# A change to a kernel

A Trainium2 kernel in Tile. Each change is traced through the code before it is run; then its result is given, and at the end why.

## The inputs

From the reference program:

~~~python
D_MODEL = 1024
BATCH = 1
SEQ = 2048
DEPTH = 1
SWA_HEAD_DIM = 64
SWA_HEADS = (D_MODEL // 2) // SWA_HEAD_DIM
SWA_WIDTH = SWA_HEADS * SWA_HEAD_DIM
SWA_PATTERNS = ((128, 1), (512, 4), (2048, 16))
SWA_ROT_DIM = SWA_HEAD_DIM // 4
MLA_NOPE_DIM = 128
MLA_ROPE_DIM = 64
MLA_V_DIM = 128
MLA_QK_DIM = MLA_NOPE_DIM + MLA_ROPE_DIM
MLA_HEADS = (D_MODEL // 2) // MLA_V_DIM
MLA_WIDTH = MLA_HEADS * MLA_V_DIM
MLA_Q_RANK = D_MODEL // 4
MLA_KV_RANK = D_MODEL // 8
Q_BLOCK = 128
MIX_WIDTH = SWA_WIDTH + MLA_WIDTH
IN_SPLITS = (SWA_WIDTH, 2 * SWA_WIDTH, 3 * SWA_WIDTH,
             3 * SWA_WIDTH + MLA_Q_RANK,
             3 * SWA_WIDTH + MLA_Q_RANK + MLA_KV_RANK)
IN_WIDTH = 3 * SWA_WIDTH + MLA_Q_RANK + MLA_KV_RANK + MLA_ROPE_DIM
D_FF = 2816
CONV_WIDTH = 3
ROPE_THETA = 500000.0
LN_EPS = 1e-5
RMS_EPS = 1e-6
NEG_INF = -1e30
DEEPNORM_ALPHA = (2.0 * DEPTH) ** 0.25
DEEPNORM_BETA = (8.0 * DEPTH) ** -0.25
~~~

The reference program's inputs, by name, type and shape:

~~~text
x: float32 [1, 2048, 1024]
positions: int32 [1, 2048]
ln_emb_g: float32 [1024]
ln_emb_b: float32 [1024]
w_in: float32 [1, 1024, 1984]
q_norm_g: float32 [1, 256]
w_uq: float32 [1, 256, 768]
kv_norm_g: float32 [1, 128]
w_ukv: float32 [1, 128, 1024]
out_norm_g: float32 [1, 1024]
w_o: float32 [1, 1024, 1024]
ln1_g: float32 [1, 1024]
ln1_b: float32 [1, 1024]
w_up: float32 [1, 1024, 5632]
conv_w: float32 [1, 3, 5632]
conv_b: float32 [1, 5632]
w_down: float32 [1, 2816, 1024]
ln2_g: float32 [1, 1024]
ln2_b: float32 [1, 1024]
~~~

## The kernel

This version passes the check below. Parts that the changes do not touch are left out, as marked.

~~~python
import math
from contextlib import ExitStack, nullcontext
import numpy as np
import concourse.bass as bass
import concourse.tile as tile
from concourse import mybir
from concourse.masks import make_identity
from concourse._compat import with_exitstack
F32 = mybir.dt.float32
F32R = mybir.dt.float32r
I32 = mybir.dt.int32
AF = mybir.ActivationFunctionType
ALU = mybir.AluOpType
AX = mybir.AxisListType
PSUM = bass.MemoryType.PSUM
DRAM = bass.MemoryType.DRAM
P = 128
S = 2048
D = 1024
NT = S // P
SWA_H = 8
MLA_H = 4
D_FF = 2816
NF = D_FF // P
ALPHA = 2.0 ** 0.25
LN_EPS = 1e-5
RMS_EPS = 1e-6
NEG = -1e30
THETA = 500000.0
class Ctx:
    pass
def bc(ap, n):
    return ap.unsqueeze(1).to_broadcast([ap.shape[0], n, ap.shape[1]])
def rstd(nc, pool, var, eps, scale, n, tag):
    u = pool.tile([P, n], F32, name=f"{tag}_u")
    y = pool.tile([P, n], F32, name=f"{tag}_y")
    t = pool.tile([P, n], F32, name=f"{tag}_t")
    nc.vector.tensor_scalar(u, var, scale, eps, ALU.mult, ALU.add)
    nc.scalar.activation(t, u, AF.Sqrt)
    nc.vector.reciprocal(y, t)
    nc.vector.tensor_tensor(t, y, y, ALU.mult)
    nc.vector.scalar_tensor_tensor(t, t, -0.5, u, ALU.mult, ALU.mult)
    nc.vector.scalar_tensor_tensor(y, t, 1.5, y, ALU.add, ALU.mult)
    return y
def split(eng, hi, lo, src):
    eng.tensor_scalar(hi, src, 1.0, 0.0, ALU.mult, ALU.add)
    eng.tensor_tensor(lo, src, hi.bitcast(F32), ALU.subtract)
def mm3(nc, out, a, b, start, stop):
    nc.tensor.matmul(out, a[0], b[0], start=start, stop=False)
    nc.tensor.matmul(out, a[0], b[1], start=False, stop=False)
    nc.tensor.matmul(out, a[1], b[0], start=False, stop=stop)
def rope_tables(tc, g, positions, pool, psum):
    nc = tc.nc
    cos = pool.tile([P, NT, 32], F32, name="cos")
    sin = pool.tile([P, NT, 32], F32, name="sin")
    with tc.tile_pool(name="rt", bufs=1, reuse_waits="tile") as rt:
        posi = rt.tile([NT, P], I32, name="posi")
        nc.sync.dma_start(posi, positions[0].rearrange("(T t) -> T t", T=NT))
        posf = rt.tile([NT, P], F32, name="posf")
        nc.vector.tensor_copy(posf, posi)
        pos = rt.tile([P, NT], F32, name="pos")
        pps = psum.tile([P, 512], F32, name="ptr")
        nc.tensor.transpose(pps[:, :NT], posf, g.ident[:NT, :NT])
        nc.vector.tensor_copy(pos, pps[:, :NT])
        inv = np.power(np.float32(THETA), -np.arange(32, dtype=np.float32) * np.float32(2.0 / 64))
        ang = rt.tile([P, NT, 32], F32, name="ang")
        for i in range(32):
            nc.vector.tensor_scalar(ang[:, :, i:i + 1], pos.unsqueeze(2), float(inv[i]), 0.0, ALU.mult, ALU.add)
        k = rt.tile([P, NT, 32], F32, name="k")
        magic = 1.5 * 2.0 ** 23
        nc.vector.tensor_scalar(k, ang, 1.0 / (2 * math.pi), magic, ALU.mult, ALU.add)
        nc.vector.tensor_scalar(k, k, -magic, 1.0, ALU.add, ALU.mult)
        c1 = 6.28125
        rest = 2 * math.pi - c1
        c2 = math.floor(rest * 2 ** 17) / 2 ** 17
        c3 = 2 * math.pi - c1 - c2
        for c in (c1, c2, c3):
            nc.vector.scalar_tensor_tensor(ang, k, -c, ang, ALU.mult, ALU.add)
        nc.vector.tensor_scalar(ang, ang, 2 * math.pi, -2 * math.pi, ALU.min, ALU.max)
        s2 = rt.tile([P, NT, 32], F32, name="s2")
        s4 = rt.tile([P, NT, 32], F32, name="s4")
        nc.scalar.activation(s2, ang, AF.Sin, scale=0.5)
        nc.scalar.activation(s4, ang, AF.Sin, scale=0.25)
        nc.vector.tensor_tensor(cos, s2, s2, ALU.mult)
        nc.vector.tensor_scalar(cos, cos, -2.0, 1.0, ALU.mult, ALU.add)
        nc.vector.tensor_tensor(s4, s4, s4, ALU.mult)
        nc.vector.tensor_scalar(s4, s4, -4.0, 2.0, ALU.mult, ALU.add)
        nc.vector.tensor_tensor(sin, s2, s4, ALU.mult)
    g.cos, g.sin = cos, sin
def rope(eng, pool, outs, x, cos, sin, n, half, tag):
    a = pool.tile([P, n, 2, half], F32, name=f"{tag}_a")
    b = pool.tile([P, n, 2, half], F32, name=f"{tag}_b")
    xv = x.rearrange("p n (t h) -> p n t h", t=2)
    for t in range(2):
        eng.tensor_tensor(a[:, :, t, :], xv[:, :, t, :], bc(cos, n), ALU.mult)
        eng.tensor_tensor(b[:, :, t, :], xv[:, :, 1 - t, :], bc(sin, n), ALU.mult)
    for o in outs:
        ov = o.rearrange("p n (t h) -> p n t h", t=2)
        eng.tensor_tensor(ov[:, :, 0, :], a[:, :, 0, :], b[:, :, 0, :], ALU.subtract)
        eng.tensor_tensor(ov[:, :, 1, :], a[:, :, 1, :], b[:, :, 1, :], ALU.add)
def phase_in(tc, g):
    nc = tc.nc
    x_v = g.x[0].rearrange("(T p) c -> T p c", p=P)
    GW = (512, 512, 512, 448)
    with ExitStack() as ctx:
        wp = ctx.enter_context(tc.tile_pool(name="in_w", bufs=1, reuse_waits="tile"))
        xp = ctx.enter_context(tc.tile_pool(name="in_x", bufs=2, reuse_waits="tile"))
        xt = ctx.enter_context(tc.tile_pool(name="in_xt", bufs=2, reuse_waits="tile"))
        pt = ctx.enter_context(tc.tile_pool(name="in_pt", bufs=3, space=PSUM, reuse_waits="tile"))
        sm = ctx.enter_context(tc.tile_pool(name="in_sm", bufs=3, reuse_waits="tile"))
        pm = ctx.enter_context(tc.tile_pool(name="in_pm", bufs=5, space=PSUM, reuse_waits="tile"))
        whi, wlo = [], []
        for j, w in enumerate(GW):
            whi.append(wp.tile([P, 8, w], F32R, name=f"whi{j}"))
            wlo.append(wp.tile([P, 8, w], F32R, name=f"wlo{j}"))
        w_v = g.w_in[0].rearrange("(k p) c -> p k c", p=P)
        gb = wp.tile([P, D], F32, name="emb_g")
        bb = wp.tile([P, D], F32, name="emb_b")
        def room(i, dtype, n):
            return g.mw.tile([P, 1536 if i < 2 else 1024], dtype, name=f"m{i}")[:, :n]
        def load_mla(i):
            raw = xp.tile([P, D], F32, name="xs")
            n = 768 if i < 2 else D
            nc.sync.dma_start(raw[:, :n], g.w_uq[0, P * i:P * i + P] if i < 2 else g.w_ukv[0])
            if i == 0:
                g.uq = [room(k, F32R, 1536).rearrange("p (k c) -> p k c", k=2) for k in range(2)]
                g.ukv = [room(k, F32R, D) for k in (2, 3)]
                g.gains = g.tab.tile([P, 3], F32, name="gq")
                nc.sync.dma_start(g.gains[:, 0:2], g.q_norm_g[0].rearrange("(k p) -> p k", p=P))
                nc.sync.dma_start(g.gains[:, 2:3], g.kv_norm_g[0].rearrange("(k p) -> p k", p=P))
            hi, lo = [w[:, i] for w in g.uq] if i < 2 else g.ukv
            nc.scalar.copy(hi, raw[:, :n])
            nc.gpsimd.tensor_tensor(lo, raw[:, :n], hi.bitcast(F32), ALU.subtract)
        def load_w(j, part):
            raw = room(part, F32, 1024).rearrange("p (k c) -> p k c", k=2)
            ks = slice(2 * part, 2 * part + 2)
            nc.sync.dma_start(raw[:, :, :GW[j]], w_v[:, ks, 512 * j:512 * j + GW[j]])
            hi, lo = whi[j][:, ks, :], wlo[j][:, ks, :]
            nc.scalar.copy(hi, raw[:, :, :GW[j]])
            (nc.gpsimd if part % 2 else nc.vector).tensor_tensor(lo, raw[:, :, :GW[j]], hi.bitcast(F32), ALU.subtract)
        def load_x(T):
            xs = xp.tile([P, D], F32, name="xs")
            nc.sync.dma_start(xs, x_v[T])
            return xs
        def norm(T, xs):
            st6 = sm.tile([P, 2, 6], F32, name="bn6")
            mv = sm.tile([P, 2], F32, name="bnmv")
            for i in range(2):
                nc.vector.bn_stats(st6[:, i, :], xs[:, 512 * i:512 * i + 512])
            nc.vector.bn_aggr(mv, st6)
            r = rstd(nc, sm, mv[:, 1:2], LN_EPS, 1.0, 1, "emb")
            nmr = sm.tile([P, 1], F32, name="nmr")
            nc.vector.scalar_tensor_tensor(nmr, mv[:, 0:1], -1.0, r, ALU.mult, ALU.mult)
            nc.scalar.activation(xs, xs, AF.Identity, bias=nmr, scale=r)
            nc.vector.tensor_tensor(xs, xs, gb, ALU.mult)
            (nc.vector if T < 3 else nc.gpsimd).tensor_tensor(xs, xs, bb, ALU.add)
            nc.scalar.dma_start(g.x0d[T], xs)
            hi = xt.tile([P, 8, P], F32R, name="xhi")
            lo = xt.tile([P, 8, P], F32R, name="xlo")
            for b in range(2):
                ps = pt.tile([P, 512], F32, name="ptr")
                for k in range(4):
                    nc.tensor.transpose(ps[:, P * k:P * k + P], xs[:, 512 * b + P * k:512 * b + P * k + P], g.ident)
                h = hi[:, 4 * b:4 * b + 4, :].rearrange("p k c -> p (k c)")
                l = lo[:, 4 * b:4 * b + 4, :].rearrange("p k c -> p (k c)")
                nc.scalar.copy(h, ps)
                nc.vector.tensor_tensor(l, ps, h.bitcast(F32), ALU.subtract)
            return hi, lo
        def product(T, j, xT):
            w = GW[j]
            ps = pm.tile([P, 512], F32, name="pmm")
            for part in range(4):
                for n, (a, b) in enumerate(((0, whi), (1, whi), (0, wlo))):
                    for k in (2 * part, 2 * part + 1):
                        nc.tensor.matmul(ps[:, :w], xT[a][:, k, :], b[j][:, k, :],
                                         start=(n == 0 and k == 0), stop=(n == 2 and k == 7))
            if j < 2:
                qk = op.tile([P, 8, 2, 64], F32, name="qk", bufs=2)
                pv = ps.rearrange("p (n d) -> p n d", n=8)
                for t in range(2):
                    nc.scalar.copy(qk[:, :, t, 16:64], pv[:, :, 16:64])
                nc.scalar.copy(qk[:, :, 0, 0:16], pv[:, :, 0:16])
                v = qk[:, :, 0, 0:16]
                rope(nc.vector, sm, [v, qk[:, :, 1, 0:16]], v, g.cos[:, T, ::4], g.sin[:, T, ::4], 8, 8, "rq")
                nc.scalar.dma_start(g.qkd[j, P * T:P * T + P], qk.rearrange("p n t d -> p (n t d)"))
            elif j == 2:
                v = op.tile([P, 8, 2, 64], F32R, name="vv")
                pv = ps.rearrange("p (n d) -> p n d", n=8)
                nc.scalar.copy(v[:, :, 0, :], pv)
                nc.vector.tensor_tensor(v[:, :, 1, :], pv, v[:, :, 0, :].bitcast(F32), ALU.subtract)
                nc.scalar.dma_start(g.vd[256 + P * T:256 + P * T + P, :], v.rearrange("p n t d -> p (n t d)").bitcast(F32))
            else:
                c = op.tile([P, 512], F32, name="cc")
                junk = op.tile([P, 256], F32, name="junk", bufs=1)
                ss = sm.tile([P, 2], F32, name="css")
                nc.scalar.activation(junk, ps[:, 0:256], AF.Square, accum_out=ss[:, 0:1])
                nc.scalar.activation(junk[:, 0:128], ps[:, 256:384], AF.Square, accum_out=ss[:, 1:2])
                nc.vector.tensor_scalar(ss[:, 1:2], ss[:, 1:2], 2.0, 0.0, ALU.mult, ALU.add)
                r = rstd(nc, sm, ss, RMS_EPS, 1.0 / 256, 2, "cr")
                nc.vector.tensor_scalar(c[:, 0:256], ps[:, 0:256], r[:, 0:1], 0.0, ALU.mult, ALU.add)
                nc.vector.tensor_scalar(c[:, 256:384], ps[:, 256:384], r[:, 1:2], 0.0, ALU.mult, ALU.add)
                nc.scalar.copy(c[:, 384:448], ps[:, 384:448])
                v = c[:, 384:448].unsqueeze(1)
                rope(nc.gpsimd if T < NT - 1 else nc.vector, sm, [v, c[:, 448:512].unsqueeze(1)], v, g.cos[:, T], g.sin[:, T], 1, 32, "rk")
                nc.scalar.dma_start(g.cd[T], c)
        xs = [load_x(0)]
        load_w(0, 0)
        nc.sync.dma_start(gb, g.ln_emb_g.unsqueeze(0).to_broadcast([P, D]))
        load_w(0, 1)
        nc.sync.dma_start(bb, g.ln_emb_b.unsqueeze(0).to_broadcast([P, D]))
        xs.append(load_x(1))
        load_w(0, 2)
        load_w(0, 3)
        W = 2
        xT = {T: norm(T, xs[T] if T < 2 else load_x(T)) for T in range(W)}
        rope_tables(tc, g, g.positions, g.tab, pt)
        op = ctx.enter_context(tc.tile_pool(name="in_o", bufs=2, reuse_waits="tile"))
        for j in range(4):
            if j:
                for part in range(4):
                    load_w(j, part)
            for T in range(W):
                product(T, j, xT[T])
        for T in range(W, NT):
            t = norm(T, load_x(T))
            for j in (0, 1, 2, 3) if T < NT - 1 else (3, 0, 1, 2):
                product(T, j, t)
            if 6 <= T < 9:
                load_mla(T - 6)
            if T == W + 2:
                zero = xp.tile([P, D], F32, name="xs")
# ... lines 232 to 234 left out
def mla_prologue(tc, g, ps_t, ps_s):
    nc = tc.nc
    with ExitStack() as ctx:
        def pool(name, bufs, **kw):
            return ctx.enter_context(tc.tile_pool(name="mp_" + name, bufs=bufs, reuse_waits="tile", **kw))
        wp = pool("w", 1)
        op = pool("o", 2)
        uq, ukv, gq = g.uq, g.ukv, g.gains
        for G in range(4):
            cs = slice(512 * G, 512 * G + 512)
            ct = [op.tile([P, 2, 512], F32, name="ct", bufs=3) for _ in range(2)]
            for i in range(2):
                nc.sync.dma_start(ct[i], g.cd[4 * G + 2 * i:4 * G + 2 * i + 2].rearrange("T p c -> p T c"))
            cq = [op.tile([P, 2, 512], F32R, name=f"cq{i}", bufs=1) for i in range(2)]
            ckv = [op.tile([P, 512], F32R, name=f"ckv{i}", bufs=1) for i in range(2)]
            for k in (2, 3, 0, 1):
                ps = ps_t.tile([P, 512], F32, name="pst")
# ... lines 252 to 257 left out
                else:
                    kr = op.tile([P, 512], F32, name="kn", bufs=4)
# ... lines 260 to 262 left out
            for h in range(MLA_H):
                ps = ps_s.tile([P, 512], F32, name="pss")
                mm3(nc, ps, [u[:, 256 * h:256 * h + P] for u in ukv], ckv, True, True)
                kn = op.tile([P, 512], F32, name="kn", bufs=4)
# ... lines 267 to 269 left out
            vo = op.tile([P, 4, 4, P], F32, name="vo", bufs=1)
            for t in range(4):
                ts_ = slice(P * t, P * t + P)
                ps = ps_s.tile([P, 4, P], F32, name="pss")
# ... lines 274 to 280 left out
            for t in range(4):
                T = 4 * G + t
                ps = ps_s.tile([P, 512], F32, name="pss")
# ... lines 284 to 288 left out
                qs = op.tile([P, 4, 64], F32, name="qs")
                nc.scalar.copy(qs.rearrange("p h c -> p (h c)"), ps[:, :256])
                qd = op.tile([P, 4, 2, 64], F32, name=f"qd{t}", bufs=1)
# ... lines 292 to 295 left out
            for h in range(MLA_H):
                qo = op.tile([P, 2, 2, 256], F32, name="qo", bufs=4)
                ps = ps_s.tile([P, 512], F32, name="pss")
# ... lines 299 to 301 left out
                ps = ps_t.tile([P, 512], F32, name="pst")
# ... lines 303 to 307 left out
def mla_core(tc, g, ps_s, ps_t, ps_o):
    nc = tc.nc
    scale = (128 + 64) ** -0.5
    with ExitStack() as ctx:
        yield from _mla_core(tc, g, ctx, ps_s, ps_t, ps_o, scale)
def _mla_core(tc, g, ctx, ps_s, ps_t, ps_o, scale):
    nc = tc.nc
    def pool(name, bufs):
        return ctx.enter_context(tc.tile_pool(name="mc_" + name, bufs=bufs, reuse_waits="tile"))
# ... lines 317 to 323 left out
    sm = pool("sm", 5)
    zero = cp.tile([P, 1], F32, name="zero1")
    nc.gpsimd.memset(zero, 0.0)
    def load_split(names, pool_, src):
        raw = rp.tile([P, 512], F32, name="raw")
        nc.sync.dma_start(raw, src)
        t = [pool_.tile([P, 512], F32R, name=n) for n in names]
        split(nc.gpsimd, t[0], t[1], raw)
        return t
    def load_first(names, pool_, src):
        out = []
        for b in range(2):
            raw = pp.tile([P, 1024], F32, name="p")
            nc.sync.dma_start(raw, src[:, 1024 * b:1024 * b + 1024])
            for c in range(2):
                hi, lo = [pool_.tile([P, 512], F32R, name=f"{names}{n}{2 * b + c}") for n in "hl"]
                r = raw[:, 512 * c:512 * c + 512]
                nc.scalar.copy(hi, r)
                (nc.vector if c else nc.gpsimd).tensor_tensor(lo, r, hi.bitcast(F32), ALU.subtract)
                out.append((hi, lo))
        return out
    def load_kv(h, names, src):
        if h == 0:
            return load_first(names, kp, src[0])
        return [load_split((f"{names}h{c}", f"{names}l{c}"), kp, src[h, :, 512 * c:512 * c + 512]) for c in range(4)]
    def load_q(h, pr):
        q = qp.tile([P, 3, 256], F32R, name="q")
        raw = rp.tile([P, 512], F32, name="raw")
        nc.sync.dma_start(raw, g.qd[h, pr])
        split(nc.gpsimd, q[:, 0, :], q[:, 1, :], raw[:, 0:256])
        nc.gpsimd.tensor_scalar(q[:, 2, :], raw[:, 256:512], 1.0, 0.0, ALU.mult, ALU.add)
        nc.gpsimd.tensor_tensor(q[64:128, 2, :], raw[64:128, 256:512], q[64:128, 2, :].bitcast(F32), ALU.subtract)
        return q
    def scores(q, b, kn):
        p = [pp.tile([P, 1024], F32, name="p") for _ in range(2)]
        mx = sm.tile([P, 4], F32, name="mx", bufs=3)
        nb = sm.tile([P, 1], F32, name="nb", bufs=3)
        den = sm.tile([P, 2], F32, name="den")
        bs = slice(P * b, P * b + P)
        for c in range(4):
            passes = ((q[:, 0, bs], kn[c][0]), (q[:, 0, bs], kn[c][1]), (q[:, 1, bs], kn[c][0]),
                      (q[:, 2, bs], kst[c][0]), (q[:, 2, bs], kst[c][1]))
            ps = ps_s.tile([P, 512], F32, name="pss")
# ... lines 367 to 376 left out
    def weigh(po, v, c, hi, lo):
        for t in range(2):
            kt = 2 * c + t
            vs = [a[:, P * (kt % 4):P * (kt % 4) + P] for a in v[kt // 4]]
            mm3(nc, po[:, :256], vs, [a[:, 256 * t:256 * t + 256] for a in (hi, lo)], kt == 0, kt == NT - 1)
    def values(parts, v, po, cs, late):
        for c in cs:
            ps = ps_t.tile([P, 512], F32, name="pst")
# ... lines 385 to 389 left out
            hi = pth.tile([P, 512], F32R, name="pt_hi")
            lo = pth.tile([P, 512], F32R, name="pt_lo")
# ... lines 392 to 401 left out
    def finish(h, blk, parts, po):
        ot = op.tile([P, 256], F32, name="ot", bufs=1)
        nc.scalar.copy(ot, po[:, :256])
        ps = ps_t.tile([P, 512], F32, name="pst")
        for i in range(2):
            nc.tensor.transpose(ps[:, P * i:P * i + P], ot[:, P * i:P * i + P], g.ident)
        o = op.tile([P, 2, P], F32, name="ob", bufs=1)
        for i in range(2):
            den = parts[i][1]
            r = sm.tile([P, 1], F32, name="rden", bufs=2)
# ... lines 412 to 421 left out
    for h in range(MLA_H):
        kn = load_kv(h, "kn", g.knd)
        v = None
        for pr in range(8):
            q = load_q(h, pr) if h + pr else first
            parts = []
            for i in range(2):
                parts.append(scores(q, i, kn))
                yield
                if pend is not None:
                    if i == 0:
                        po = ps_o.tile([P, 512], F32, name="pso")
# ... lines 434 to 440 left out
    po = ps_o.tile([P, 512], F32, name="pso")
    yield from values(pend[2], pend[3], po, range(8), late)
    finish(*pend[:3], po)
def swa_masks(tc, pool):
    nc = tc.nc
    masks = {}
    m = pool.tile([P, 256], F32, name="mask_mid")
    nc.gpsimd.memset(m, 0.0)
    for sign in (1, -1):
        nc.gpsimd.affine_select(m, m, pattern=[[sign, 256]], base=64 - sign * 64, channel_multiplier=-sign,
                                compare_op=ALU.is_ge, fill=NEG)
    masks["mid"] = m
    masks["all"] = m[:, 64:192]
    return masks
def swa(tc, g, ps_t, ps_o):
    nc = tc.nc
    scale = 64 ** -0.5
    with ExitStack() as ctx:
        def pool(name, bufs, **kw):
            return ctx.enter_context(tc.tile_pool(name="sw_" + name, bufs=bufs, side="right", reuse_waits="tile", **kw))
        cp = pool("c", 1)
        masks = swa_masks(tc, cp)
        two = cp.tile([P, 64], F32, name="two")
# ... lines 464 to 469 left out
        wp = pool("w", 2)
        op = pool("o", 1)
        st = pool("st", 2)
        def prep(h):
            qs = [sp.tile([P, S], F32R, name=n) for n in ("qhh", "qll")]
            ks = sp.tile([P, S + 512], F32R, name="kst")
            for a in (0, 256 + S):
                nc.gpsimd.memset(ks[:, a:a + 256].bitcast(F32), 0.0)
            for j in range(2):
                for c in range(4):
                    raw = ring().bitcast(F32)[:, :512].rearrange("p (t c) -> p t c", t=4)
                    nc.sync.dma_start(raw, g.qkd[j, 512 * c:512 * c + 512, P * h:P * h + P].rearrange("(T p) c -> p T c", p=P))
                    ps = ps_t.tile([P, 512], F32, name="pst")
# ... lines 483 to 494 left out
        def load_v(h, pat, gi):
            cs = slice(P * h, P * h + P)
            v = vp.tile([P, 5, P], F32R, name="v")
# ... lines 498 to 507 left out
        def ring():
            return lp.tile([P, 640], F32R, name="raw")
        def gather(pat, gi, qs, ks):
            out = []
            if pat == 2:
# ... lines 513 to 522 left out
            return out, ks
        def operands(pat, gi, blk, qs, ks):
            if pat == 1:
                b = 4 * gi + blk
                side = "first" if b == 0 else "last" if b == 15 else "mid"
                return [q[:, P * b:P * b + P] for q in qs], ks[:, 192 + P * b:448 + P * b], side
            if pat == 2:
                side = "first" if blk == 0 else "last" if blk == 3 else "mid"
                return [q[:, blk] for q in qs], ks[:, P * blk:P * blk + 256], side
            r = 4 * gi + blk
            return [q[:, blk] for q in qs], ks[:, 256 + r:256 + S:16], "all"
        def scores(pat, gi, qs, ks, mx):
            n = 256 if pat < 3 else P
            per = 512 // n
            sc = scp.tile([P, 4, n], F32, name=f"sc{n}", bufs=8 if pat < 3 else 4)
            if pat > 1:
                qs, ks = gather(pat, gi, qs, ks)
            for bank in range(4 // per):
                ps = ps_t.tile([P, per, n], F32, name="pst")
# ... lines 542 to 559 left out
        def numerators(sc, nb, den):
            for blk in range(4):
                nc.scalar.activation(sc[:, blk, :], sc[:, blk, :], AF.Exp, bias=nb[:, blk:blk + 1], scale=scale,
                                     accum_out=den[:, blk:blk + 1])
        def flip(pat, p):
            slots = 8 if pat < 3 else 4
            th = wp.tile([P, 8, P], F32R, name="th")
            tl = wp.tile([P, 8, P], F32R, name="tl")
            for bank in range(slots // 4):
                ps = ps_t.tile([P, 4, P], F32, name="pst")
# ... lines 570 to 578 left out
        def values(pat, gi, th, tl, v, o):
            po = ps_o.tile([P, 4, P], F32, name="pso")
# ... lines 581 to 593 left out
        def rows_of(t, n):
            ps = ps_t.tile([P, 512], F32, name="pst")
            nc.tensor.transpose(ps[:n, :P], t, g.ident)
            r = st.tile([32, P], F32, name="rows", bufs=1)[:16]
            nc.vector.tensor_copy(r[:n], ps[:n, :P])
            return r
        def columns_of(r, n, name):
            ps = ps_t.tile([P, 512], F32, name="pst")
            nc.tensor.transpose(ps[:, :n], r[:n], g.ident[:n, :n])
            t = st.tile([P, n], F32, name=name)
            nc.vector.tensor_copy(t, ps[:, :n])
            return t
        spread = "(b p q) -> p b q"
        def maxima_out(h, mx):
            nc.sync.dma_start(g.std[h, 1].rearrange(spread, b=4, q=4), mx[1].rearrange("p (b q) -> p b q", q=4))
            r = rows_of(mx[0], NT)
            nc.sync.dma_start(g.std[h, 0].rearrange("(T p) -> T p", p=P), r)
        def maxima_in(h, mx):
            t = st.tile([P, 2, 16], F32, name="m12")
            nc.sync.dma_start(t, g.std[h, 0:2].rearrange("j (p r) -> p j r", r=16))
            nb = st.tile([P, 16], F32, name="nb3")
            nc.vector.tensor_tensor(nb, t[:, 0], t[:, 1], ALU.max)
            nc.vector.tensor_tensor(nb, nb, mx[2], ALU.max)
            nc.vector.tensor_scalar(nb, nb, -scale, 0.0, ALU.mult, ALU.add)
            nc.sync.dma_start(g.std[h, 2].rearrange("(p r) -> p r", r=16), nb)
            return nb
        def biases(h):
            nb2 = st.tile([P, 16], F32, name="nb2")
            nc.sync.dma_start(nb2.rearrange("p (b q) -> p b q", q=4), g.std[h, 2].rearrange(spread, b=4, q=4))
            r = st.tile([32, P], F32, name="rows", bufs=1)[:16]
            nc.sync.dma_start(r, g.std[h, 2].rearrange("(T p) -> T p", p=P))
            return columns_of(r, NT, "nb1"), nb2
        def sums_out(h, den):
            nc.sync.dma_start(g.std[h, 3].rearrange(spread, b=4, q=4), den[1].rearrange("p (b q) -> p b q", q=4))
            nc.sync.dma_start(g.std[h, 4].rearrange("(p r) -> p r", r=16), den[2])
        def combine(h, o, den):
            r = st.tile([32, P], F32, name="rows", bufs=1)
# ... lines 631 to 635 left out
            for c in range(2):
                ps = ps_t.tile([P, 8, 64], F32, name="pst")
                for i in range(8):
                    T = 8 * c + i
# ... lines 640 to 644 left out
        groups = [(pat, gi) for pat in (3, 2, 1) for gi in range(4)]
        def part(t, pat, gi):
            return t[pat - 1][:, gi::4] if pat == 2 else t[pat - 1][:, 4 * gi:4 * gi + 4]
        def stat(name):
            return [st.tile([P, NT], F32, name=f"{name}{j}") for j in range(3)]
        prev = None
        for h in range(SWA_H + 1):
# ... lines 652 to 656 left out
            if prev:
# ... lines 658 to 662 left out
                o = op.tile([P, S], F32, name="o")
# ... lines 664 to 692 left out
TC_ARGS = dict(schedule_with_timeline_sim=True)
LEAD = 8
LAG = 2
LOOK = 2
SWA_WEIGHT = 2.0
OUT_LAG = 3
REST = 4
SWA_STEPS = (8 + REST + 1 + 47 + 2) * SWA_H
STOP = object()
ORDER = (0, 1, 5, 4, 6, 2, 3)
def attention(tc, g, late):
    with ExitStack() as ctx:
        swa_ps = [late.enter_context(tc.tile_pool(name=f"at_p{n}", bufs=b, space=PSUM, side="right", reuse_waits="tile"))
                  for n, b in (("x", 2), ("y", 1))]
        mla_ps = [ctx.enter_context(tc.tile_pool(name=f"at_p{n}", bufs=b, space=PSUM, reuse_waits="tile"))
                  for n, b in (("s", 2), ("t", 2), ("o", 1))]
        def mla():
            yield from mla_prologue(tc, g, mla_ps[1], mla_ps[0])
            g.tab_stack.close()
            yield from mla_core(tc, g, *mla_ps)
# ... lines 713 to 731 left out
def phase_out(tc, g, ctx, pm, pt):
    nc = tc.nc
    def pool(name, bufs, **kw):
        return ctx.enter_context(tc.tile_pool(name="out_" + name, bufs=bufs, side="right", reuse_waits="tile", **kw))
    wp = pool("w", 1)
    xp = pool("x", 2)
    sm = pool("sm", 3)
    w = [[wp.tile([P, D], F32R, name=f"w{n}{k}") for k in range(8)] for n in "hl"]
    w_v = g.w_o[0].rearrange("(k p) c -> p k c", p=P)
    consts = []
    for name, src in (("og", g.out_norm_g), ("l1g", g.ln1_g), ("l1b", g.ln1_b)):
        t = wp.tile([P, D], F32, name=name)
# ... lines 744 to 746 left out
    for k in range(8):
        raw = xp.tile([P, D], F32, name="o" if k % 2 else "x0")
# ... lines 749 to 751 left out
    def head(T):
        o = xp.tile([P, D], F32, name="o")
        nc.sync.dma_start(o, g.od[T])
        x0 = xp.tile([P, D], F32, name="x0")
        nc.sync.dma_start(x0, g.x0d[T])
        ss = sm.tile([P, 2], F32, name="ss")
        hi = xp.tile([P, 8, P], F32R, name="ohi")
        lo = xp.tile([P, 8, P], F32R, name="olo")
# ... lines 760 to 767 left out
        for i in range(2):
            ps = pt.tile([P, 512], F32, name="pso")
# ... lines 770 to 776 left out
    def tail(T, hi, lo, y):
        bn = sm.tile([P, 2, 6], F32, name="bn")
        mv = sm.tile([P, 2], F32, name="mv")
        for j in range(2):
            cs = slice(512 * j, 512 * j + 512)
            ps = pm.tile([P, 512], F32, name="pst")
# ... lines 783 to 790 left out
        if T < NT - 1:
            nmr = sm.tile([P, 1], F32, name="nmr")
# ... lines 793 to 801 left out
    for T in range(NT + 1):
# ... lines 803 to 810 left out
def ffn_up(tc, g, before, late, last):
    nc = tc.nc
    H = S // 2
    W = 256
    EARLY = (0, 5, 1)
    with ExitStack() as ctx:
        def pool(name, bufs, **kw):
            return ctx.enter_context(tc.tile_pool(name="up_" + name, bufs=bufs, reuse_waits="tile", **kw))
        g.hp = hp = last.enter_context(tc.tile_pool(name="up_h", bufs=8, reuse_waits="tile"))
        lp = last.enter_context(tc.tile_pool(name="up_l", bufs=1, reuse_waits="tile"))
# ... lines 821 to 823 left out
        pt = pool("pt", 2, space=PSUM)
        w_v = g.w_up[0].rearrange("(k p) f -> p k f", p=P)
        x = {n: [xe.tile([P, 2, 4, W], F32R, name=f"x{n}{c}") for c in "hl"] for n in EARLY}
        kept = {}
        def halves(hi, lo, src, eng):
            nc.scalar.copy(hi, src)
            eng.tensor_tensor(lo, src, hi.bitcast(F32), ALU.subtract)
        def combos(blocks, s, k):
            b11, b12, b21, b22 = blocks
            late_ = len(x) < 7
            def temp(n):
                if not late_ or n in x:
                    return tp.tile([P, W], F32, name="t" if n == 5 else f"t{n}")
                if n not in kept:
                    kept[n] = hp.tile([P, 4, W], F32, name="h")
                return kept[n][:, k, :]
            c12 = tp.tile([P, W], F32, name="c12")
# ... lines 841 to 852 left out
        def tokens(half, s):
            nat = []
            def load(k):
                n = hp.tile([P, 4, 2, P], F32, name="h")
                for t in range(4):
                    r = H * half + W * s + 512 * (t // 2) + P * (t % 2)
                    nc.sync.dma_start(n[:, t], g.x1d[r:r + P].rearrange("p (a k d) -> p a k d", a=2, k=4)[:, :, k, :])
                nat.append(n)
# ... lines 861 to 863 left out
            for k in range(4):
                blocks = []
                for a in range(2):
                    ps = pt.tile([P, 512], F32, name="pt")
# ... lines 868 to 874 left out
        def load_weights(f, tile_):
            raw = []
            for i in range(2):
                r = tile_()
                nc.sync.dma_start(r, w_v[:, :, D_FF * i + P * f:D_FF * i + P * f + P])
                raw += [r[:, 0:4, :], r[:, 4:8, :]]
            return raw
        def weights(f, ahead=True):
            raw = load_weights(f, lambda: rp.tile([P, 8, P], F32, name="raw")) if ahead else begun
            a11, a12, a21, a22 = raw
            s1, s2, s4 = [sp.tile([P, 4, P], F32, name=f"s{i}") for i in range(3)]
# ... lines 886 to 892 left out
            for n in ORDER:
                hi, lo = [wp.tile([P, 4, P], F32R, name=f"w{n_}") for n_ in "hl"]
# ... lines 895 to 898 left out
        def products(s, w, u):
            n_ = 2 * W if s is None else W
            us = [[u[r][:, 1 + 512 * c + W * (s or 0):][:, :n_] for c in range(2)] for r in range(2)]
            def product(n, ps=None):
                first = ps is None
                if first:
                    ps = pm.tile([P, 512], F32, name="pm")
                for m, (a, b) in enumerate(((0, 0), (0, 1), (1, 0))):
                    for k in range(4):
                        if s is None:
                            o, r = ps.rearrange("p (s j) -> p s j", s=2), x[n][b][:, :, k, :]
                        else:
                            o, r = ps[:, :W], x[n][b][:, s, k, :]
                        nc.tensor.matmul(o, w[n][a][:, k, :], r,
                                         start=first and m == 0 and k == 0,
                                         stop=m == 2 and k == 3, skip_group_check=not first)
                return ps
# ... lines 916 to 937 left out
        def begin(half, f):
            u = [hp.tile([P, H + 2], F32, name="h") for _ in range(2)]
            for r in range(2):
                nc.gpsimd.tensor_copy(u[r][:, 0:1], edge[:, NF * r + f, 1:2])
                nc.gpsimd.memset(u[r][:, H + 1:H + 2], 0.0)
            return u
        def conv(half, f, u):
# ... lines 945 to 950 left out
            h = hp.tile([P, H + 2], F32, name="h")[:, :H]
            for r in range(2):
                c = NF * r + f
                acc = pc.tile([P, H], F32, name="pc")
# ... lines 955 to 967 left out
            if f % 2:
                y0, y1 = ys
                ys.clear()
                if half == 1 and f == NF - 1:
                    g.rest = lambda: store(half, f, y0, y1, [hp.tile([P, 2, 512], F32, name="h") for _ in range(2)])
                else:
                    c = yp.tile([P, 3, 512], F32, name="yc")
                    store(half, f, y0, y1, (c[:, 0:2], c[:, 2:3]))
                yield
        def store(half, f, y0, y1, c):
            a11, a21, a12, a22 = [y[:, 512 * i:512 * i + 512] for y in (y0, y1) for i in range(2)]
            s1, s2, s4 = c[0][:, 0], c[0][:, 1], c[1][:, 0]
            row_combos(a11, a12, a21, a22, s1, s2, s4)
            for n, o in enumerate((a11, a12, s4, a22, s1, s2, a21)):
                nc.sync.dma_start(g.yd[half, :, :, f // 2, n, :].rearrange("i p t -> p i t"),
                                  o.rearrange("p (i t) -> p i t", t=P))
        def row_combos(a11, a12, a21, a22, s1, s2, s4):
            nc.gpsimd.tensor_tensor(s1, a21, a22, ALU.add)
            nc.gpsimd.tensor_tensor(s2, s1, a11, ALU.subtract)
            nc.gpsimd.tensor_tensor(a21, a11, a21, ALU.subtract)
            nc.gpsimd.tensor_tensor(s4, a12, s2, ALU.subtract)
        def between():
            c = cp.tile([P, 2 * NF], F32, name="last")
            t = cp.tile([P, 2 * NF], F32, name="tap")
# ... lines 992 to 996 left out
            g.lasts = o = lp.tile([P, NF // 2, 7], F32, name="lasts")
# ... lines 998 to 1002 left out
        def together(main, *sides):
            sides = [s for s in sides if s]
            while next(main, STOP) is not STOP:
                for s in sides:
                    next(s, None)
            for s in sides:
                for _ in s:
                    pass
        cwb = cp.tile([P, 4, 2 * NF], F32, name="cw")
        cw, cb = cwb[:, 0:3, :], cwb[:, 3, :]
        edge = cp.tile([P, 2 * NF, 4], F32, name="edge")
        nc.gpsimd.memset(edge, 0.0)
        rows = hp.tile([2 * NF, 4, P], F32, name="h")
        for t in range(4):
            nc.sync.dma_start(rows[:, t, :], (g.conv_w[0, t] if t < 3 else g.conv_b[0]).rearrange("(f p) -> f p", p=P))
        ps = pt.tile([P, 512], F32, name="pt")
# ... lines 1019 to 1022 left out
        def early():
            yield from tokens(0, 0)
            next(second)
            begun.extend(load_weights(0, lambda: hp.tile([P, 8, P], F32, name="h")))
            yield
# ... lines 1028 to 1030 left out
        g.w_pool = wp = last.enter_context(tc.tile_pool(name="up_w", bufs=8, side="right", reuse_waits="tile"))
        xl = ctx.enter_context(tc.tile_pool(name="up_xl", bufs=1, side="right", reuse_waits="tile"))
# ... lines 1033 to 1036 left out
        pm = pool("pm", 4, space=PSUM)
# ... lines 1038 to 1040 left out
        for n in (4, 6, 2, 3):
            x[n] = [xl.tile([P, 2, 4, W], F32R, name=f"x{n}{c}") for c in "hl"]
# ... lines 1043 to 1045 left out
        for half in range(2):
            for f in range(NF):
                u = begin(half, f)
                ahead = weights((f + 1) % NF) if (half, f) != (1, NF - 1) else down_ahead(tc, g, lambda: rp.tile([P, D], F32, name="raw"))
                wn = {}
                def following():
                    nonlocal wn
                    for got in ahead:
                        wn = got
                        yield
# ... lines 1056 to 1068 left out
def down_weights(tc, g, pool, slot, p, raw):
# ... lines 1070 to 1078 left out
    for n in ORDER:
        if n == 3:
            nc.gpsimd.tensor_tensor(b21, b21, t2, ALU.subtract)
        hi, lo = [pool.tile([P, 512], F32R, name=f"w{c}" if slot == 0 else f"w{slot}{n}{c}") for c in "hl"]
# ... lines 1083 to 1086 left out
def down_operands(tc, g, blk, p, raw, room=None):
    nc = tc.nc
    a = raw()[:, :7 * P].rearrange("p (n t) -> p n t", n=7)
    nc.sync.dma_start(a, g.yd[blk // 4, blk % 4, :, p])
    if blk == 3:
        nc.gpsimd.tensor_copy(a[:, :, P - 1], g.lasts[:, p, :])
    hi = g.hp.tile([P, 7, P], F32R, name="h")
    lo = room[:, :7 * P].rearrange("p (n t) -> p n t", n=7) if room else g.hp.tile([P, 7, P], F32R, name="h")
    nc.scalar.copy(hi, a)
    (nc.gpsimd if p % 2 else nc.vector).tensor_tensor(lo, a, hi.bitcast(F32), ALU.subtract)
    return [[o[:, n, :] for o in (hi, lo)] for n in range(7)]
def down_ahead(tc, g, raw):
    g.w_down_ops = {}
    g.first = []
    for n, _ in enumerate(down_weights(tc, g, g.w_pool, 0, 0, raw)):
        if n in (3, 5):
            g.first.append([down_operands(tc, g, ROWS[len(g.first)], 0, raw)])
        yield
ROWS = (4, 5, 6, 7, 0, 1, 2, 3)
DOWN = (1, 2, 2, 2, 1, 3)
def ffn_down(tc, g):
    nc = tc.nc
    with ExitStack() as ctx:
        def pool(name, bufs, **kw):
            return ctx.enter_context(tc.tile_pool(name="dn_" + name, bufs=bufs, reuse_waits="tile", **kw))
# ... lines 1112 to 1114 left out
        wp = pool("w1", 1)
        sm = pool("sm", 3)
# ... lines 1117 to 1119 left out
        raw = lambda: rp.tile([P, D], F32, name="raw")
        raw_y = lambda: yr.tile([P, 7 * P], F32, name="a")
        def room(i):
            blk = ROWS[i - 3]
            return [zp.tile([P, D], F32R, name=f"z{8 * (blk // 4) + blk % 4 + t}") for t in (0, 4)]
        def finish(Ts, end=False):
            n = len(Ts)
            bn = sm.tile([P, n, 2, 6], F32, name="bn")
            mv = sm.tile([P, n, 2], F32, name="mv")
# ... lines 1129 to 1132 left out
            nm = sm.tile([P, n], F32, name="nm")
            nc.vector.tensor_scalar(nm, mv[:, :, 0], -1.0, 0.0, ALU.mult, ALU.add)
            centred = []
            for i, T in enumerate(Ts):
                for j in range(2):
                    t = pe.tile([P, 512], F32, name="pe")
# ... lines 1139 to 1149 left out
        def block(blk, ps_, y, first, last):
# ... lines 1151 to 1153 left out
            def product(n, ps, fresh):
                for m, (a, b) in enumerate(((0, 0), (0, 1), (1, 0))):
                    for i, p in enumerate(ps_):
                        nc.tensor.matmul(ps, y[i][n][a], g.w_down_ops[p, n][b],
                                         start=fresh and m == 0 and i == 0,
                                         stop=m == 2 and i == len(ps_) - 1, skip_group_check=not fresh)
            def into(o, ps):
                if first and o not in begun:
                    begun.add(o)
                    o = dict(z11=z11, z12=z12, z21=z21, z22=z22)[o]
                    nc.vector.scalar_tensor_tensor(o, o, ALPHA, ps, ALU.mult, ALU.add)
                else:
                    o = dict(z11=z11, z12=z12, z21=z21, z22=z22)[o]
                    nc.vector.tensor_tensor(o, ps, o, ALU.add)
            a = pa.tile([P, 512], F32, name="pa")
            product(0, a, True)
            b = pb.tile([P, 512], F32, name="pb")
            nc.scalar.copy(b, a)
            yield
            e = pe.tile([P, 512], F32, name="pe")
# ... lines 1174 to 1195 left out
        def residual(blk):
            for t in (0, 4):
                t += 8 * (blk // 4) + blk % 4
                z[t] = zp.tile([P, D], F32, name=f"z{t}")
                nc.sync.dma_start(z[t], g.x1d[P * t:P * t + P, :])
        for blk in ROWS[:2]:
            residual(blk)
        for _ in range(3):
            ps = pb.tile([P, 512], F32, name="pb")
            nc.tensor.matmul(ps, g.first[0][0][0][0], g.w_down_ops[0, 0][0], start=True, stop=True)
        before = None
# ... lines 1207 to 1236 left out
def tile_hybrid_layer(ctx, tc, x, positions, ln_emb_g, ln_emb_b, w_in, q_norm_g, w_uq, kv_norm_g, w_ukv,
                      out_norm_g, w_o, ln1_g, ln1_b, w_up, conv_w, conv_b, w_down, ln2_g, ln2_b, out):
    nc = tc.nc
    g = Ctx()
    for k, v in list(locals().items()):
        if k not in ("g", "ctx", "tc", "nc"):
            setattr(g, k, v)
    dr = ctx.enter_context(tc.tile_pool(name="dram", bufs=1, space=DRAM))
    g.x0d = dr.tile([NT, P, D], F32, name="x0d")
    g.qkd = dr.tile([2, S, 1024], F32, name="qkd")
    g.vd = dr.tile([S + 512, 1024], F32, name="vd")
    g.x1d = dr.tile([S, D], F32, name="x1d")
    g.std = dr.tile([SWA_H, 5, S], F32, name="std")
    g.cd = dr.tile([NT, P, 512], F32, name="cd")
    g.qd = dr.tile([MLA_H, 8, P, 512], F32, name="qd")
    g.knd = dr.tile([MLA_H, P, S], F32, name="knd")
    g.vmd = dr.tile([MLA_H, P, S], F32, name="vmd")
    g.krd = dr.tile([P, S], F32, name="krd")
    g.yd = dr.tile([2, 4, P, NF // 2, 7, P], F32, name="yd")
    g.od = dr.tile([NT, P, 1024], F32, name="od")
    const = ctx.enter_context(tc.tile_pool(name="const", bufs=1))
    g.ident = const.tile([P, P], F32, name="ident")
    make_identity(nc, g.ident)
    g.tab_stack = ExitStack()
    g.tab, g.mw = [g.tab_stack.enter_context(tc.tile_pool(name=n, bufs=1, reuse_waits="tile")) for n in ("tab", "mw")]
    phase_in(tc, g)
    late = ExitStack()
    rest = attention(tc, g, late)
    last = ctx.enter_context(ExitStack())
    ffn_up(tc, g, rest, late, last)
    ffn_down(tc, g)
    last.close()
_INS = ["x", "positions", "ln_emb_g", "ln_emb_b", "w_in", "q_norm_g", "w_uq", "kv_norm_g", "w_ukv", "out_norm_g",
        "w_o", "ln1_g", "ln1_b", "w_up", "conv_w", "conv_b", "w_down", "ln2_g", "ln2_b"]
def kernel(**inputs):
# ... lines 1272 to 1276 left out
    for name in _INS:
        a = np.ascontiguousarray(inputs[name])
        arrays[f"in_{name}"] = a
        args.append(nc.dram_tensor(f"in_{name}", a.shape, mybir.dt.from_np(a.dtype), kind="ExternalInput").ap())
    out = nc.dram_tensor("out_0", (1, S, D), F32, kind="ExternalOutput").ap()
# ... lines 1282 to 1286 left out
~~~

## The check

Each version is built for the chip and then run in the instruction-level simulator with its race detector on. The run must end, and the outputs must be finite and agree with the reference within bounds. A version can fail by a data race, a semaphore race, a deadlock, NaN or inf, wrong values, a read of memory that it has not written, or a refusal by the build. The simulator fills memory that was never written with NaN and refuses most reads of bytes that still belong to an earlier tile. Tile gives a tile its slot at its first write; tiles of one tag take their slots in the order in which the code first writes them, while other ready work may be reordered; a deadlock over slots is found when the kernel is built.

## Change 1, to the kernel above

~~~diff
--- before.py
+++ after.py
@@ -49,7 +49,7 @@
     nc.tensor.matmul(out, a[0], b[0], start=start, stop=False)
     nc.tensor.matmul(out, a[0], b[1], start=False, stop=False)
     nc.tensor.matmul(out, a[1], b[0], start=False, stop=stop)
-def rope_tables(tc, g, positions, pool, psum):
+def rope_tables(tc, g, positions, pool, psum, inv):
     nc = tc.nc
     cos = pool.tile([P, NT, 32], F32, name="cos")
     sin = pool.tile([P, NT, 32], F32, name="sin")
@@ -62,10 +62,8 @@
         pps = psum.tile([P, 512], F32, name="ptr")
         nc.tensor.transpose(pps[:, :NT], posf, g.ident[:NT, :NT])
         nc.vector.tensor_copy(pos, pps[:, :NT])
-        inv = np.power(np.float32(THETA), -np.arange(32, dtype=np.float32) * np.float32(2.0 / 64))
         ang = rt.tile([P, NT, 32], F32, name="ang")
-        for i in range(32):
-            nc.vector.tensor_scalar(ang[:, :, i:i + 1], pos.unsqueeze(2), float(inv[i]), 0.0, ALU.mult, ALU.add)
+        nc.vector.tensor_tensor(ang, pos.unsqueeze(2).to_broadcast([P, NT, 32]), bc(inv, NT), ALU.mult)
         k = rt.tile([P, NT, 32], F32, name="k")
         magic = 1.5 * 2.0 ** 23
         nc.vector.tensor_scalar(k, ang, 1.0 / (2 * math.pi), magic, ALU.mult, ALU.add)
@@ -116,6 +114,26 @@
         w_v = g.w_in[0].rearrange("(k p) c -> p k c", p=P)
         gb = wp.tile([P, D], F32, name="emb_g")
         bb = wp.tile([P, D], F32, name="emb_b")
+        def rows_to_all():
+            raw = early.tile([16, P], F32, name="gbr")
+            for i, v in enumerate((g.ln_emb_g, g.ln_emb_b)):
+                nc.sync.dma_start(raw[8 * i:8 * i + 8, :], v.rearrange("(k p) -> k p", p=P))
+            one = early.tile([16, 16], F32R, name="one16")
+            nc.scalar.copy(one, g.ident[:16, :16])
+            hi = early.tile([16, P], F32R, name="gbh")
+            lo = early.tile([16, P], F32R, name="gbl")
+            nc.scalar.copy(hi, raw)
+            nc.vector.tensor_tensor(lo, raw, hi.bitcast(F32), ALU.subtract)
+            res = []
+            for i in range(4):
+                ps = pm.tile([P, 512], F32, name="pmm")
+                for k in range(4):
+                    r = 4 * i + k
+                    sel = one[:, r:r + 1].to_broadcast([16, P])
+                    nc.tensor.matmul(ps[:, P * k:P * k + P], sel, hi, start=k == 0, stop=False)
+                    nc.tensor.matmul(ps[:, P * k:P * k + P], sel, lo, start=False, stop=k == 3)
+                res.append(ps)
+            return res[0:2], res[2:4]
         def room(i, dtype, n):
             return g.mw.tile([P, 1536 if i < 2 else 1024], dtype, name=f"m{i}")[:, :n]
         def load_mla(i):
@@ -135,13 +153,40 @@
             raw = room(part, F32, 1024).rearrange("p (k c) -> p k c", k=2)
             ks = slice(2 * part, 2 * part + 2)
             nc.sync.dma_start(raw[:, :, :GW[j]], w_v[:, ks, 512 * j:512 * j + GW[j]])
+            return raw
+        def split_w(j, part, raw):
+            ks = slice(2 * part, 2 * part + 2)
             hi, lo = whi[j][:, ks, :], wlo[j][:, ks, :]
             nc.scalar.copy(hi, raw[:, :, :GW[j]])
-            (nc.gpsimd if part % 2 else nc.vector).tensor_tensor(lo, raw[:, :, :GW[j]], hi.bitcast(F32), ALU.subtract)
+            nc.vector.tensor_tensor(lo, raw[:, :, :GW[j]], hi.bitcast(F32), ALU.subtract)
         def load_x(T):
             xs = xp.tile([P, D], F32, name="xs")
             nc.sync.dma_start(xs, x_v[T])
             return xs
+        def transposed(xs, b, hi, lo):
+            ps = pt.tile([P, 512], F32, name="ptr")
+            for k in range(4):
+                nc.tensor.transpose(ps[:, P * k:P * k + P], xs[:, 512 * b + P * k:512 * b + P * k + P], g.ident)
+            h = hi[:, 4 * b:4 * b + 4, :].rearrange("p k c -> p (k c)")
+            l = lo[:, 4 * b:4 * b + 4, :].rearrange("p k c -> p (k c)")
+            nc.scalar.copy(h, ps)
+            nc.vector.tensor_tensor(l, ps, h.bitcast(F32), ALU.subtract)
+        def norm_first(T, xs, gs, bs):
+            st6 = sm.tile([P, 2, 6], F32, name="bn6")
+            mv = sm.tile([P, 2], F32, name="bnmv")
+            for i in range(2):
+                nc.vector.bn_stats(st6[:, i, :], xs[:, 512 * i:512 * i + 512])
+            nc.vector.bn_aggr(mv, st6)
+            r = rstd(nc, sm, mv[:, 1:2], LN_EPS, 1.0, 1, "emb")
+            hi = xt.tile([P, 8, P], F32R, name="xhi")
+            lo = xt.tile([P, 8, P], F32R, name="xlo")
+            for b in range(2):
+                h = xs[:, 512 * b:512 * b + 512]
+                nc.vector.scalar_tensor_tensor(h, h, mv[:, 0:1], gs[b], ALU.subtract, ALU.mult)
+                nc.vector.scalar_tensor_tensor(h, h, r, bs[b], ALU.mult, ALU.add)
+                transposed(xs, b, hi, lo)
+            nc.scalar.dma_start(g.x0d[T], xs)
+            return hi, lo
         def norm(T, xs):
             st6 = sm.tile([P, 2, 6], F32, name="bn6")
             mv = sm.tile([P, 2], F32, name="bnmv")
@@ -158,13 +203,7 @@
             hi = xt.tile([P, 8, P], F32R, name="xhi")
             lo = xt.tile([P, 8, P], F32R, name="xlo")
             for b in range(2):
-                ps = pt.tile([P, 512], F32, name="ptr")
-                for k in range(4):
-                    nc.tensor.transpose(ps[:, P * k:P * k + P], xs[:, 512 * b + P * k:512 * b + P * k + P], g.ident)
-                h = hi[:, 4 * b:4 * b + 4, :].rearrange("p k c -> p (k c)")
-                l = lo[:, 4 * b:4 * b + 4, :].rearrange("p k c -> p (k c)")
-                nc.scalar.copy(h, ps)
-                nc.vector.tensor_tensor(l, ps, h.bitcast(F32), ALU.subtract)
+                transposed(xs, b, hi, lo)
             return hi, lo
         def product(T, j, xT):
             w = GW[j]
@@ -203,22 +242,37 @@
                 v = c[:, 384:448].unsqueeze(1)
                 rope(nc.gpsimd if T < NT - 1 else nc.vector, sm, [v, c[:, 448:512].unsqueeze(1)], v, g.cos[:, T], g.sin[:, T], 1, 32, "rk")
                 nc.scalar.dma_start(g.cd[T], c)
+        early_stack = ExitStack()
+        early = early_stack.enter_context(tc.tile_pool(name="in_e", bufs=1, reuse_waits="tile"))
+        warm = early.tile([P, 1], F32, name="warm")
+        nc.gpsimd.memset(warm, 1.0)
+        nc.scalar.activation(warm, warm, AF.Sqrt)
+        W = 2
         xs = [load_x(0)]
-        load_w(0, 0)
-        nc.sync.dma_start(gb, g.ln_emb_g.unsqueeze(0).to_broadcast([P, D]))
-        load_w(0, 1)
-        nc.sync.dma_start(bb, g.ln_emb_b.unsqueeze(0).to_broadcast([P, D]))
+        gp, bp = rows_to_all()
+        raw = [load_w(0, 0)]
         xs.append(load_x(1))
-        load_w(0, 2)
-        load_w(0, 3)
-        W = 2
-        xT = {T: norm(T, xs[T] if T < 2 else load_x(T)) for T in range(W)}
-        rope_tables(tc, g, g.positions, g.tab, pt)
+        raw += [load_w(0, part) for part in range(1, 4)]
+        inv = early.tile([P, 32], F32, name="inv")
+        for i, v in enumerate(np.power(np.float32(THETA), -np.arange(32, dtype=np.float32) * np.float32(2.0 / 64))):
+            nc.gpsimd.memset(inv[:, i:i + 1], float(v))
+        xT = [norm_first(0, xs[0], gp, bp)]
+        for t, ps in ((gb, gp), (bb, bp)):
+            for b in range(2):
+                nc.scalar.copy(t[:, 512 * b:512 * b + 512], ps[b])
+        halves = [[t[:, 512 * b:512 * b + 512] for b in range(2)] for t in (gb, bb)]
+        for part in range(2):
+            split_w(0, part, raw[part])
+        xT.append(norm_first(1, xs[1], *halves))
+        for part in range(2, 4):
+            split_w(0, part, raw[part])
+        rope_tables(tc, g, g.positions, g.tab, pt, inv)
+        early_stack.close()
         op = ctx.enter_context(tc.tile_pool(name="in_o", bufs=2, reuse_waits="tile"))
         for j in range(4):
             if j:
                 for part in range(4):
-                    load_w(j, part)
+                    split_w(j, part, load_w(j, part))
             for T in range(W):
                 product(T, j, xT[T])
         for T in range(W, NT):
~~~

### Trace

1. The diff, in order.
 - `rope_tables` takes `inv`; 32 `tensor_scalar` calls become one `tensor_tensor` of two broadcasts into `ang`.
 - `rows_to_all` is new: tiles `gbr`, `one16`, `gbh`, `gbl` in pool `early`, four `pmm` PSUM tiles, 32 matmuls.
 - `load_w` is cut into a load and `split_w`, whose subtraction is now always on VectorE.
 - `transposed` is factored out of `norm`; `norm_first` is new.
 - The driver opens pool `in_e`, writes `warm`, `inv`, loads tags `xs` and `m0`..`m3`, fills `gb` and `bb` by copies from PSUM, then closes `in_e` before `in_o` opens. `xT` becomes a list.

2. `gbr` contents. For i=0, `raw[0:8]` receives g as 8 rows of 128; for i=1, `raw[8:16]` receives b. All 16x128 elements are written before `nc.scalar.copy(hi, raw)` and the subtraction into `lo`. The DMA destination at partition 8 is dim 0 only, so the partition rule is kept. `one` is the full 16x16 corner of `g.ident`, which `make_identity` writes before `phase_in`. No unwritten byte is read.

3. Selector product. Does `sel` broadcast the right row? A matmul gives `lhsT.T @ rhs`, with `sel` [16,128] equal to column r of the identity repeated. Hence out[m,n] = sum over q of I[q,r]*hi[q,n] = hi[r,n] for all 128 m. With r=4i+k: i=0,k=0 gives g[0:128] in columns 0:128; i=1,k=3 gives r=7, g[896:1024] in columns 384:512; i=2,k=0 gives r=8, b[0:128]; i=3,k=3 gives r=15. `res[0:2]` are the halves of g, `res[2:4]` those of b. Both operands are F32R tiles in SBUF starting at partition 0, K=16, output 128 fp32 columns inside one 2 KiB bank. The weights pattern has step 0; this is a read, and it names nothing outside `one`. hi plus lo restores nearly all of the fp32 value, times an exact 1.

4. Written bits in one bank. `start=k == 0` is on the hi matmul of k=0 only.
 - k=0: the bank's bits clear, columns 0:128 are overwritten, lo adds.
 - k=1: start=False. Are bits of columns 128:256 clear? Yes: the Trainium skill (PSUM page) states that `first_mm` clears the whole bank on the written quadrants, and M=128 touches all four. hi overwrites and sets the bits, lo adds.
 - k=3: the same, with stop on the last lo matmul.
 This is the documented idiom for disjoint columns in one bank, and matmuls complete in program order. How the group check views one group spread over four column ranges is not printed; as one bank-wide group it opens once and closes once.

5. PSUM slots. `in_pt` 3 plus `in_pm` 5 is 8 banks, unchanged. `rows_to_all` takes four of the five `pmm` slots. Could a later `pmm` be needed before these release? The readers are `norm_first(0, ...)` and four `nc.scalar.copy`. Neither needs a `pmm`; they need `ptr`, `xhi` and `xlo`, with 3, 2 and 2 slots. The first `product` comes after all of them in code order, takes slot five, and later ones follow the releases. No cycle arises. VectorE and ScalarE both read `gp[b]`; Tile orders two engines on the same bank of a tile, so the collision hazard is covered.

6. `norm_first(0)`. First op: in0 `h` in SBUF, scalar `mv[:, 0:1]`, in1 `gs[b]` in PSUM: one PSUM tensor input, within the VectorE limit of one. Shapes are [P,512] on both. Result (x-mean)*g. Second op: times `r`, plus b. That equals ((x-mean)*r)*g+b, the old formula. In place is exact overlap of source and output, the form already used for `xs`. `transposed(xs, b, hi, lo)` for b=0 reads columns 0:512 only, already final; b=1 writes 512:1024 and then transposes it. `g.x0d[T]` is stored after both halves.

7. `norm_first(1)` with `halves`. `gb` and `bb` are filled for columns 0:512 and 512:1024 by the four copies before it. Later `norm(T)` from T=2 reads the full `gb` and `bb`, which have all 1024 columns written. The removed DMAs leave no reader without a writer.

8. `xs` tag, two slots: load 0, load 1, then `load_x(2)` in the loop. Before the change the same two were live. Slot 0 is released after its transposes and its `x0d` store, neither of which depends on `load_x(2)`.

9. Room tiles. `load_w(0,0..3)` take `m0`..`m3`, bufs=1 each, four different tags, all live at once. Does any second request precede its split? The first is `load_w(1, 0)` inside `split_w(j, part, load_w(j, part))`, after `split_w(0, 0, raw[0])`. Each tag has one pending holder, whose readers are already in the code. For j=3, `GW[3]`=448: the load writes columns :448 and `split_w` reads `raw[:, :, :GW[j]]`, the same 448. All eight k rows of `whi[0]` and `wlo[0]` are written by parts 0..3 before `product(0, 0, ...)`. `load_mla` later reuses m0..m3 after j=3's splits, as its place in the code requires.

10. Rope angles. `inv` has 32 columns, each written by a memset with `float(v)`; `bc(inv, NT)` is [P,16,32] with inv[p,i] at (T,i). `pos.unsqueeze(2).to_broadcast([P, NT, 32])` gives pos[p,T]. The product at T=5, i=31 is pos[5]*inv[31], as in the old loop. Both are SBUF at partition 0, legal for VectorE. The values are float32 powers, so the memset keeps them exactly.

11. Pool nesting and lifetime. `in_e` opens after `in_pm`; `rt` opens and closes inside `rope_tables`, then `early_stack.close()`, then `in_o`. The order is last in, first out. Tiles of `in_o` may lie over `inv` or `gbh`; could a write overtake a read? `reuse_waits="tile"` carries the waits, and the readers (the `ang` product, the selector matmuls) are already traced. Size: `rt` is about 9 KiB and `in_e` about 2 KiB, against `in_o` near 21 KiB in the same place. The peak does not grow.

12. Small matters. `warm` is memset to 1.0 before the Sqrt, so it yields 1. `pm`, `early` and `W` exist when first used; `op` is opened before `product` runs. `raw` at driver level does not shadow the locals of `load_mla` and `load_w`. `xT` as a list is indexed with 0 and 1 only. Lines 232 to 234 of `phase_in` are left out; the printed diff does not alter them.

13. Weighing. No fault was reached. The riskiest new access is the start=False write to columns 128:512 of each `pmm` bank, closed by `start=k == 0` clearing the whole bank before them; the remaining doubt is how that group and the step-0 weights are checked. The forecast is that the version will pass.

Verdict before the run: it passes the check (chance of passing: 85 in 100).

### Result

The version passed the check.

## Why change 1 passed

A near version was refused by the build:

~~~text
ValueError: Not enough space for pool "in_o" with 21 kb per partition, max_allocated=0 in MemoryType.SB. There was 20 kb per partition left
  Pool allocated at kernel.py:268
  line 1334, in kernel: tile_hybrid_layer(tc, *args, out)
~~~

From that version to this one:

~~~diff
--- before.py
+++ after.py
@@ -116,11 +116,11 @@
         bb = wp.tile([P, D], F32, name="emb_b")
         def rows_to_all():
-            raw = wp.tile([16, P], F32, name="gbr")
+            raw = early.tile([16, P], F32, name="gbr")
             for i, v in enumerate((g.ln_emb_g, g.ln_emb_b)):
                 nc.sync.dma_start(raw[8 * i:8 * i + 8, :], v.rearrange("(k p) -> k p", p=P))
-            one = wp.tile([16, 16], F32R, name="one16")
+            one = early.tile([16, 16], F32R, name="one16")
             nc.scalar.copy(one, g.ident[:16, :16])
-            hi = wp.tile([16, P], F32R, name="gbh")
-            lo = wp.tile([16, P], F32R, name="gbl")
+            hi = early.tile([16, P], F32R, name="gbh")
+            lo = early.tile([16, P], F32R, name="gbl")
             nc.scalar.copy(hi, raw)
             nc.vector.tensor_tensor(lo, raw, hi.bitcast(F32), ALU.subtract)
@@ -243,5 +243,7 @@
                 rope(nc.gpsimd if T < NT - 1 else nc.vector, sm, [v, c[:, 448:512].unsqueeze(1)], v, g.cos[:, T], g.sin[:, T], 1, 32, "rk")
                 nc.scalar.dma_start(g.cd[T], c)
-        warm = sm.tile([P, 1], F32, name="warm")
+        early_stack = ExitStack()
+        early = early_stack.enter_context(tc.tile_pool(name="in_e", bufs=1, reuse_waits="tile"))
+        warm = early.tile([P, 1], F32, name="warm")
         nc.gpsimd.memset(warm, 1.0)
         nc.scalar.activation(warm, warm, AF.Sqrt)
@@ -252,5 +254,5 @@
         xs.append(load_x(1))
         raw += [load_w(0, part) for part in range(1, 4)]
-        inv = wp.tile([P, 32], F32, name="inv")
+        inv = early.tile([P, 32], F32, name="inv")
         for i, v in enumerate(np.power(np.float32(THETA), -np.arange(32, dtype=np.float32) * np.float32(2.0 / 64))):
             nc.gpsimd.memset(inv[:, i:i + 1], float(v))
@@ -266,4 +268,5 @@
             split_w(0, part, raw[part])
         rope_tables(tc, g, g.positions, g.tab, pt, inv)
+        early_stack.close()
         op = ctx.enter_context(tc.tile_pool(name="in_o", bufs=2, reuse_waits="tile"))
         for j in range(4):
~~~

The tightest place for SBUF space in `phase_in` is where `in_o` opens. That pool needs 2 x 4096 (`qk`) + 2 x 4096 (`vv`) + 2 x 2048 (`cc`) + 1024 (`junk`) = 21504 bytes per partition, the message's 21 kb.

The near version kept `gbr`, `gbh` and `gbl` (512 bytes each), `one16` (64) and `inv` (128) in `wp`, and `warm` in three-slot `sm`. That is 1728 bytes plus `warm`, held while `in_o` was open, and the build found only 20 kb left.

Here they sit in `in_e`, and `early_stack.close()` runs before `op = ctx.enter_context(...)`. While `in_e` is open, the only pool above it is `rt`: 2 x 512 + 64 + 4 x 2048 = 9280 bytes. The two together take about 11 KB, below `in_o`. The deciding rule comes from the message: a pool must fit in what the open pools leave.

The new data flow also holds. `start=k == 0` clears a bank once, and each later column range overwrites and then adds its `lo` part, as the PSUM page states. VectorE takes one PSUM input per instruction, and `gb` and `bb` are full before `norm_first(1, ...)`.

The trace in hindsight. Step 11 decided it: it placed `in_e` under `rt`, found it closed before `in_o`, and compared roughly 9 and 2 KiB with 21 KiB. The sums are 9280, about 1760 and 21504 bytes, so its estimates stand.



The pass settles the doubts left in steps 4 and 13: one accumulation group over four column ranges is accepted, and so are the step-0 `sel` weights. It settles them for the build and simulator only; a chip run is not run. Step 12 names left-out lines of `phase_in`, on which nothing was rested.

To carry over. When a change adds small setup tiles to a kernel with nearly full SBUF, check which pool holds them and whether it closes before the next large pool opens.
